# A change to a kernel

A Trainium2 kernel in raw Bass. Each change is traced through the code before it is run; then its result is given, and at the end why.

## The inputs

From the reference program:

~~~python
D_MODEL = 1024
BATCH = 1
SEQ = 256
DEPTH = 2
DH = 64
QBLK = 128
NSA_HEADS = 8
NSA_GROUPS = 2
NSA_R = NSA_HEADS // NSA_GROUPS
L_CMP = 32
D_CMP = 16
CMP_HIDDEN = 128
L_SLC = 64
N_SEL = 8
WINDOW = 512
MLA_HEADS = 4
MLA_NOPE = 64
MLA_ROPE = 32
MLA_V = 64
MLA_Q_LORA = 384
MLA_KV_LORA = 128
ROPE_THETA = 10000.0
FOX_HEADS = 4
XA_HEADS = 4
MEM_LEN = 256
D_FF = 4 * D_MODEL
T5_BUCKETS = 32
T5_MAX_DIST = 128
NSA_W = NSA_HEADS * DH
NSA_KV = NSA_GROUPS * DH
MLA_W = MLA_HEADS * MLA_V
FOX_W = FOX_HEADS * DH
XA_W = XA_HEADS * DH
IN_SIZES = (NSA_W, NSA_KV, NSA_KV, NSA_KV, NSA_KV, NSA_KV, NSA_KV, 3 * NSA_HEADS,
            MLA_Q_LORA, MLA_KV_LORA, MLA_ROPE,
            FOX_W, FOX_W, FOX_W, FOX_HEADS)
N_IN = sum(IN_SIZES)
DN_ALPHA = (2 * DEPTH) ** 0.25
DN_BETA = (8 * DEPTH) ** -0.25
LN_EPS = 1e-5
RMS_EPS = 1e-6
NEG = -1e30
FORCE = 1e4
BRANCH_W = D_MODEL // 2
N_BRANCHES = 3
POOL_WINDOWS = (2, 4, 8, 16)
POOL_GROUPS = 4
RET_HEADS = 4
RET_CHUNK = 128
def setup_inputs(seed=0):
    out = dict(first_inputs(seed))
    for name, value in second_inputs(seed + 1).items():
        if name != "x":
            out[name + "_2"] = value
    return out
def setup_inputs(seed=0):
    import zlib
    import numpy as np
    out = dict(_drawn_inputs(seed))
    spreads = {}
    factors = {'cmp_pe': 6.588,
     'mla_q_norm': 8.0,
     'mla_kv_norm': 8.0,
     'b_ada_2': 4.66,
     'pool_scale_2': 3.999,
     'ret_norm_g_2': 6.827,
     'rwkv_w2_2': 7.319,
     'rwkv_a0_2': 7.826,
     'rwkv_k_k_2': 3.738,
     'rwkv_k_a_2': 3.877,
     'rwkv_ln_w_2': 7.105,
     'rwkv_ln_b_2': 43.423}
    for name, (base, spread) in spreads.items():
        noise = np.random.default_rng([zlib.crc32(name.encode()), seed]).standard_normal(out[name].shape)
        drawn = base * np.exp(spread * noise) if base else spread * noise
        out[name] = __import__('jax').numpy.asarray(drawn.astype(out[name].dtype))
    for name, factor in factors.items():
        out[name] = (out[name] * factor).astype(out[name].dtype)
    return out
~~~

## The kernel

This version passes the check below. Parts that the changes do not touch are left out, as marked.

~~~python
import collections
from contextlib import ExitStack
import numpy as np
import concourse.bass as bass
from concourse import mybir
F32 = mybir.dt.float32
I32 = mybir.dt.int32
F32R = mybir.dt.float32r
ALU = mybir.AluOpType
ACT = mybir.ActivationFunctionType
AX = mybir.AxisListType.X
L = 2
# ... lines 13 to 18 left out
    table, at = {}, 0
# ... lines 20 to 34 left out
def piece_keys():
    keys = []
    for l in range(L):
# ... lines 38 to 57 left out
SECOND = """rw6 rw0 rw1 rw2 rw3 rw4 rw5 rq0 rq1 rk0 rk1 u0 u1 rv0 rv1 rg0 rg1 pg0 pg1
         wg0 wg1 h0_0 h0_1 h0_2 h0_3 h1_0 h1_1 h1_2 h1_3 h2_0 h2_1 h2_2 h2_3 bw0_0 bw0_1 bw1_0 bw1_1
         bw2_0 bw2_1 out0 out1 out2 out3"""
LATER = FIRST.replace("misc fq", "fq misc")
PLAN = [(l, key, NARROW.get(key, PW)) for parts in ((FIRST, LATER), (SECOND, SECOND)) for l in range(L)
# ... lines 63 to 88 left out
    def now(self):
        return self.sem, self.n
# ... lines 91 to 101 left out
        self.e, self.met = e, {}
    def wait_ge(self, sem, n):
        if self.met.get(id(sem), 0) < n:
            self.met[id(sem)] = n
            self.e.wait_ge(sem, n)
# ... lines 107 to 154 left out
class Mem:
    def __init__(self, nc, ctx):
# ... lines 157 to 171 left out
        self.x3 = v(x, t=2, c=1024)
        self.small = sb(ctx, "small", 160)
        self.adac = sb(ctx, "adac", 48)
        self.v2 = sb(ctx, "v2", L * V2N)
# ... lines 176 to 178 left out
        self.cst = v(sb(ctx, "cst", 36 * L), l=L, c=36)
        s1 = ExitStack()
        S = lambda n, c: sb(s1, n, c)
# ... lines 182 to 188 left out
        self.v1 = S("v1", L * V1N)
# ... lines 190 to 222 left out
        self.hs = hs = S("hs", 384)
        self.hk4 = v(hs[:, 0:64], g=2, n=32)
        self.hv4 = v(hs[:, 64:320], g=2, j=4, n=32)
# ... lines 226 to 244 left out
        S = lambda n, c: sb(s2, n, c)
# ... lines 246 to 257 left out
        self.bt = v(S("bt_", 1024), c=4, n=256)
        self.kt = v(S("kt_", 1024), c=4, n=256)
# ... lines 260 to 265 left out
        self.sc2 = S("sc2", 160)
# ... lines 267 to 274 left out
        self.fgr = self.AR.rearrange("p c n a k -> p (c n a k)")[:, 0:1024]
        self.A2 = [None] * L
        zs = [None] * L
        for l in range(L):
# ... lines 279 to 363 left out
class Engines:
    def __init__(self, nc, ctx, A, out):
# ... lines 366 to 369 left out
        self.scr = nc.dram_tensor("scr", (8, 512), F32, kind="Internal").ap()
        self.sems = {n: sem(n + "_done") for n in ("tensor", "vector", "scalar", "gpsimd")}
        arrivals = ["xT0", "xT1", "fq half", "cg", "c", "v2", "pos", "freq", "c1", "v1", "oh", "x", "memT", "late", "fg", "rows",
                    "c2", "v2b", "scr", "toep", "out0", "out1", "uq", "w1k", "w1v", "xk", "xv"] + [f"piece{i}" for i in range(RAW)] \
            + [f"ada{i}" for i in range(ADA_SLOTS)]
        self.sems |= {n: sem(n + "_here") for n in arrivals}
        self.at = collections.defaultdict(lambda: (None, 0))
# ... lines 377 to 388 left out
def tensor_program(w, K):
    e, M, P, ps, at, done = w.e, K.mem, K.tensor, K.psum, K.at, K.done
# ... lines 391 to 399 left out
    def weights(l, key):
        return K.part(PIECE[l, key])
# ... lines 402 to 448 left out
    def wide(l, name, key, j, xT, x_at, first=True, last=True, tiles=(0, 1)):
        kh, ch = j // 2, j % 2
        hl = [v(h, k=4, c=512) for h in weights(l, key)]
        for i in tiles:
            t = ps.take(w, name, i, ch, l, keep=True) if first and kh == 0 else ps[name, i, ch, l]
# ... lines 454 to 458 left out
            if last and kh == 1:
                m.then_inc(*P(name, i, ch, l))
                ps.give(name, i, ch, l)
# ... lines 462 to 488 left out
    def queries(l, u, j):
        kind, i, p = u
        h = pair_heads(u)[j]
        tok = slice(i * 128, (i + 1) * 128)
        if kind[0] == "n":
            r = slice(64 * (h // 4), 64 * (h // 4) + 64)
# ... lines 495 to 497 left out
        r = slice(64 * (h % 2), 64 * (h % 2) + 64)
# ... lines 499 to 520 left out
        nt, S = key_tiles(u), M.Sr[slot(l, u)]
# ... lines 522 to 564 left out
    def job1(l, name):
# ... lines 566 to 625 left out
        elif name == "kc":
# ... lines 627 to 629 left out
            w.wait_ge(*at["hs", 0, l])
# ... lines 631 to 635 left out
            w.wait_ge(*at["hs", 1, l])
            for g in range(2):
                last = mm(t[:, g * 256:(g + 1) * 256], M.hs[:, 64 + 128 * g:192 + 128 * g],
                          w2v.unsqueeze(1).to_broadcast([128, 4, 64]), True, True)
            last.then_inc(*P("vc", l))
    def cmp_scores(l, i):
# ... lines 642 to 646 left out
        for j in range(4):
            for g in range(2):
                r = slice(64 * g, 64 * g + 64)
# ... lines 650 to 741 left out
    def cross(l):
# ... lines 743 to 768 left out
        for ch in range(2):
            cross_out(l, 1, ch)
# ... lines 771 to 792 left out
    def cross_out(l, i, ch):
        hl = [v(h, k=2, c=1024) for h in weights(l, "xo")]
        w.wait_ge(*at["xOT", i, l])
        t = ps.take(w, "xo", i, ch, l)
        for k in range(2):
            low_half(l, "xo", k, 2)
            last = mm3(t[:, :], [h[:, k, i * 128:(i + 1) * 128] for h in M.A1],
                       [h[:, k, ch * 512:(ch + 1) * 512] for h in hl], k == 0, k == 1)
        last.then_inc(*P("xo", i, ch, l))
    def mlp(l):
# ... lines 803 to 808 left out
        if l < L - 1:
# ... lines 810 to 814 left out
    for l in range(L):
# ... lines 816 to 819 left out
    def heads_of(h):
        return slice(64 * h, 64 * h + 64)
    def half(r):
        return slice(64 * r, 64 * r + 64)
# ... lines 824 to 843 left out
    def prepare(l, jobs):
# ... lines 845 to 854 left out
        for j in (6, 0, 1, 2, 3, 4, 5):
            nch = 2 if j < 6 else 1
            gemmT(l, ("rw", j), f"rw{j}", X, ("X", "h", l), widths=(128,) * nch, ncol=128 * nch)
            if j == 4:
                t = ps.take(w, "ksum", l)
                w.wait_ge(*at["kk2", l])
                for c in range(4):
                    last = mm(t[0:8, 0:256], M.hsel[:, c, :], M.kt[:, c, :], c == 0, c == 3)
# ... lines 863 to 891 left out
        turn_heads(l, (("bN",), ("kN",)), [t[:, :, 0:128] for t in (M.bt, M.kt)])
# ... lines 893 to 933 left out
        for i in range(2):
            t = ps.take(w, "ret", i, l)
            for h in range(4):
                w.wait_ge(*at["ST", h, l])
                o, c = t[:, h * 128:(h + 1) * 128], slice(h * 128, (h + 1) * 128)
# ... lines 939 to 1005 left out
    def chunk(l, i, jobs):
        Z = M.Z[l]
        key_scores(l, i, "GB", M.bt, (0, 1))
        key_scores(l, i, "GB", M.bt, (2, 3))
        ts = halves("LM", i, l)
        for r, q, k in crossed(4):
            h, c, tok = half(r), 2 * q + k // 2, slice(64 * (k % 2), 64 * (k % 2) + 64)
            last = mm(ts[q][h, 64 * k:64 * k + 64], M.AR[h, c, i, 0, tok], M.bt[h, c, i * 128:(i + 1) * 128][:, tok], True, True)
        made(last, "LM", i, l)
        jobs.fill()
        for lv in range(1, 6):
# ... lines 1017 to 1036 left out
            if lv == 4:
                key_scores(l, i, "GK", M.kt, (0, 1))
                key_scores(l, i, "GK", M.kt, (2, 3))
# ... lines 1040 to 1091 left out
    for l in range(L):
# ... lines 1093 to 1107 left out
def vector_program(w, K):
    e, M, V, ps, at, done = w.e, K.mem, K.vector, K.psum, K.at, K.done
    X, x3, xh3, small, ui = M.X, M.x3, M.xh3, M.small, M.ui
# ... lines 1111 to 1113 left out
    def split_to(n, half=1):
        while state["split"] <= min(2 * n + half, 2 * len(PLAN) - 1):
            m, h = divmod(state["split"], 2)
            state["split"] += 1
            if not low_on_pool(m):
                raw, (hi, lo), c = K.raw(m), K.part(m), PLAN[m][2] // 2
# ... lines 1120 to 1127 left out
    def bank(*name):
        w.wait_ge(*done[name if len(name) > 1 else name[0]])
        return ps[name]
# ... lines 1131 to 1135 left out
    def residual(l, name, i, ch):
        o, t = x3[:, i, ch * 512:(ch + 1) * 512], bank(name, i, ch, l)
        e.scalar_tensor_tensor(out=o, in0=o, scalar=ALPHA, in1=t[:, :], op0=ALU.mult, op1=ALU.add).then_inc(*V())
        ps.free((name, i, ch, l), V.now())
        w.wait_ge(*V.now())
        stats(i, ch)
    def stats(i, ch):
        q = 64 + 24 * i + 6 * ch
        e.bn_stats(small[:, q:q + 6], x3[:, i, ch * 512:(ch + 1) * 512]).then_inc(*V())
# ... lines 1145 to 1150 left out
    def normalize(l, n, i):
# ... lines 1152 to 1155 left out
        if i:
# ... lines 1157 to 1161 left out
            e.tensor_scalar(xh3[:, 1, 0:512], x3[:, 1, 0:512], s[:, 26:27], s[:, 31:32], ALU.subtract,
                            ALU.mult).then_inc(*V("xh", 1, 0, name, l))
    def add_and_norm(l, name, n, following):
        for i in range(2):
            for ch in range(2):
                residual(l, name, i, ch)
                if i and ch == 0:
# ... lines 1169 to 1211 left out
    def column(table, u):
        p = u[2]
        c = slice(p, p + 5, 4) if u[0][0] == "n" else slice(2 * p, 2 * p + 2)
# ... lines 1215 to 1223 left out
    def soften(l, u):
# ... lines 1225 to 1233 left out
        S = M.Sr[slot(l, u)][:, :, 0:nk]
        scale = float(96 ** -0.5) if u[0] == "m" else 0.125
        e.scalar_tensor_tensor(out=S, in0=b, scalar=scale, in1=mask_of(u), op0=ALU.mult, op1=ALU.add).then_inc(*V())
# ... lines 1237 to 1239 left out
        e.tensor_reduce(column(M.nmv, u), S, AX, ALU.max, negate=True).then_inc(*V("max", u, l))
# ... lines 1241 to 1308 left out
    def cmp_hidden(l, s_):
        t = bank(f"h{s_}", l)
        ga, gb, bias = M.hs[:, 320:350], M.hs[:, 352:382], M.hs[:, 350:351]
# ... lines 1312 to 1323 left out
    def cmp_active(l, s_):
        ga, gb = M.hs[:, 320:350], M.hs[:, 352:382]
# ... lines 1326 to 1328 left out
        if s_ == 0:
            e.tensor_tensor(M.hk4[:, :, 0:15], v(gb, g=2, n=15), v(ga, g=2, n=15), ALU.mult).then_inc(*V("hs", 0, l))
        else:
            for g in range(2):
                e.tensor_tensor(M.hv4[:, g, :, 0:15], gb[:, 15 * g:15 * g + 15].unsqueeze(1).to_broadcast([128, 4, 15]),
                                ga[:, 15 * g:15 * g + 15].unsqueeze(1).to_broadcast([128, 4, 15]),
                                ALU.mult).then_inc(*V("hs", 1, l))
# ... lines 1336 to 1441 left out
        e.tensor_tensor(v(M.xtmp, h=8, d=64), v(t[:, :], h=8, d=64), ri.unsqueeze(2).to_broadcast([128, 8, 64]),
                        ALU.mult).then_inc(*V())
# ... lines 1444 to 1467 left out
    def mixer(l):
# ... lines 1469 to 1490 left out
        for bq in (2, 1, 0):
            for j in range(4):
# ... lines 1493 to 1499 left out
                else:
                    tmp = M.Pr[k % 2]
                    k += 1
                    e.scalar_tensor_tensor(out=tmp, in0=g, scalar=1.0, in1=t[:, :], op0=ALU.add, op1=ALU.mult).then_inc(*V())
                    ps.free((("br", bq, j), l), V.now())
                    w.wait_ge(*V.now())
                    e.tensor_tensor(m, m, tmp, ALU.add).then_inc(*V("merged", bq, j, l))
# ... lines 1507 to 1527 left out
    def cross(l):
# ... lines 1529 to 1544 left out
        for ch in range(2):
            residual(l, "xo", 0, ch)
# ... lines 1547 to 1556 left out
    def angles():
        small_, cs, tmp = small, M.cs, M.Pr[0]
# ... lines 1559 to 1562 left out
        ang, rr = v(tmp[:, 0:128], t=2, d=64), v(tmp[:, 128:256], t=2, d=64)
# ... lines 1564 to 1609 left out
    def mlp(l):
# ... lines 1611 to 1632 left out
        if l < L - 1:
# ... lines 1634 to 1636 left out
        for ch in range(2):
            residual(l, "dn", 0, ch)
# ... lines 1639 to 1646 left out
    def last_norm(l, i):
# ... lines 1648 to 1650 left out
        for h in range(2):
            c = slice(512 * h, 512 * h + 512)
            e.scalar_tensor_tensor(out=x3[:, i, c], in0=x3[:, i, c], scalar=small[:, 24 + 2 * i:25 + 2 * i], in1=M.rows[:, c],
# ... lines 1654 to 1656 left out
        for h in range(2):
            c = slice(512 * h, 512 * h + 512)
            w.wait_ge(*begun[h])
            e.scalar_tensor_tensor(out=x3[:, i, c], in0=x3[:, i, c], scalar=small[:, 30 + i:31 + i],
                                   in1=M.rows[:, 1024 + 512 * h:1536 + 512 * h], op0=ALU.mult, op1=ALU.add).then_inc(
                *V("x done", i, h, 0))
    def sum_squares(b, i):
        w.wait_ge(*at["squares", i, b])
        q = small[:, 36 + 2 * i:38 + 2 * i]
        e.scalar_tensor_tensor(out=M.sc2[:, 2 + i:3 + i], in0=q[:, 0:1], scalar=1e-6, in1=q[:, 1:2], op0=ALU.add,
                               op1=ALU.add).then_inc(*V("rvar", i, b))
    def scale_rows(b, i):
        w.wait_ge(*at["rrstd", i, b])
        e.tensor_scalar(M.Z[b].xs[:, i, 0:512], x3[:, i, 0:512], M.sc2[:, 4 + i:5 + i], None, ALU.mult).then_inc(
# ... lines 1671 to 1678 left out
    def low_of(b, i, q):
        n_ = slice(i * 128, (i + 1) * 128)
# ... lines 1681 to 1698 left out
    for l in range(L):
# ... lines 1700 to 1703 left out
    sc2 = M.sc2
# ... lines 1705 to 1746 left out
    def headnorm(banks, name, n, d, eps, dsts):
        nh = n * len(banks)
        st, mv = sc2[:, 48:48 + 6 * nh], sc2[:, 100:100 + 2 * nh]
        mv2 = mv.rearrange("p (h a) -> p h a", a=2)
        va, rv = sc2[:, 120:120 + nh], sc2[:, 130:130 + nh]
# ... lines 1752 to 1772 left out
    def prepare(l, jobs):
# ... lines 1774 to 1783 left out
        for j in (6, 0, 1, 2, 3, 4, 5):
# ... lines 1785 to 1797 left out
            if j in (2, 3):
                w.wait_ge(*V.now())
                for c in (2 * j - 4, 2 * j - 3):
                    e.tensor_scalar(M.bt[:, c, :], M.k4[:, c, :], second_vectors(l, "kk")[:, c:c + 1], None, ALU.mult).then_inc(
# ... lines 1802 to 1806 left out
        for cp in range(2):
            t = bank("kn", cp, l)
            o = M.bt[:, 2 * cp:2 * cp + 2, :]
# ... lines 1810 to 1814 left out
        lw, cu, aa, r4, k4, v4, ee, bt, kt = M.lw, M.cu, M.aa, M.r4, M.k4, M.v4, Z.ee, M.bt, M.kt
# ... lines 1816 to 1818 left out
        e.tensor_tensor(kt, bt, aa, ALU.mult).then_inc(*V("bt a", l))
        for c in range(4):
            for i in range(2):
                n_ = slice(i * 128, (i + 1) * 128)
# ... lines 1823 to 1826 left out
        sS, mid = sc2[:, 36:40], sc2[:, 40:48]
# ... lines 1828 to 1846 left out
        e.scalar_tensor_tensor(out=ar_a, in0=spl(lw), scalar=-1.0, in1=spl(bt), op0=ALU.mult, op1=ALU.mult).then_inc(*V("ar a", l))
        w.wait_ge(*at["e-", l])
        w.wait_ge(*V.now())
        e.tensor_tensor(bt, kt, ee, ALU.mult).then_inc(*V("b", l))
        w.wait_ge(*at["kd", l])
        w.wait_ge(*V.now())
        e.tensor_tensor(kt, k4, ee, ALU.mult).then_inc(*V("k", l))
# ... lines 1854 to 1916 left out
    def turn_y(l, i):
        n_ = slice(i * 128, (i + 1) * 128)
        w.wait_ge(*at["scaled", l])
        for q in range(2):
            t = bank("wT", q, i, l)
            e.tensor_tensor(M.bt[:, 2 * q:2 * q + 2, n_], v(t[:, 0:256], c=2, n=128), M.sgW[:, 2 * q:2 * q + 2, n_],
# ... lines 1923 to 1925 left out
        e.tensor_tensor(M.sgW[:, :, n_], M.bt[:, :, n_], M.bon[:, :, n_], ALU.add).then_inc(*V("oW", i, l))
    def rwkv_low(l, i):
        n_ = slice(i * 128, (i + 1) * 128)
# ... lines 1929 to 1935 left out
    def chunk(l, i, jobs):
# ... lines 1937 to 1943 left out
        else:
            w.wait_ge(*done["chunk", 0, l])
            w.wait_ge(*V.now())
        key_scores(l, i, "GB", Z.GB)
        for q in range(2):
            keep_where(lev(M.sl), Z.LM[:, 4 * q:4 * q + 4, :], part("LM", q, i, l)).then_inc(*V())
            ps.free(("LM", q, i, l), V.now())
        w.wait_ge(*V.now())
        for q in range(2):
            gs = slice(4 * q, 4 * q + 4)
            e.tensor_tensor(Z.MM[:, gs, 0, :], Z.GBd[:, gs, 0:64], lev(M.lev[:, 0, :]), ALU.mult).then_inc(*V())
            e.tensor_tensor(Z.MM[:, gs, 1, :], Z.LM[:, gs, :], lev(M.lev1t), ALU.mult).then_inc(*V("MM", q, 0, i, l))
        jobs.fill()
        for lv in range(1, 6):
            for q in range(2):
                t = part("t1", q, lv, i, l)
                if lv > 1:
                    w.wait_ge(*done["mm", 1, lv - 1, i, l])
                e.tensor_tensor(Z.T1[:, 4 * q:4 * q + 4, :], t, lev(M.lev[:, lv, :]), ALU.mult).then_inc(*V("T1", q, lv, i, l))
                ps.free(("t1", q, lv, i, l), V.now())
            if lv == 5:
                if i == 0:
                    w.wait_ge(*at["GK zero", l])
                key_scores(l, i, "GK", Z.GK)
            jobs.fill()
            for q in range(2):
                t = v(bank("mm", q, lv, i, l)[:, :], g=4, a=2, k=64)
                m = Z.MM[:, 4 * q:4 * q + 4]
                if lv < 5:
                    e.tensor_tensor(m, m, t, ALU.add).then_inc(*V("MM", q, lv, i, l))
                else:
                    e.tensor_tensor(m[:, :, 0, :], m[:, :, 0, :], t[:, :, 0, :], ALU.add).then_inc(*V("MM", q, lv, i, l))
                ps.free(("mm", q, lv, i, l), V.now())
            if (i, lv) == (0, 1):
                gate_affine(l)
            if (i, lv) == (1, 2):
                turn_y(l, 0)
            if (i, lv) == (1, 3):
                rwkv_low(l, 0)
            if lv < 5:
                jobs.fill()
        cols = lambda name, q, *rest: v(bank(name, q, *rest)[:, 0:128], c=2, d=64)
        for q in range(2):
            t = v(bank("W", q, i, l)[:, 0:256], c=2, s=2, d=64)
            e.tensor_copy(Z.Wn[:, 2 * q:2 * q + 2], t).then_inc(*V("Wn", 0, i, l))
            ps.free(("W", q, i, l), V.now())
        jobs.fill()
        solved(l, i, 0)
        jobs.fill()
        for q in range(2):
            o = Z.Wn[:, 2 * q:2 * q + 2, 1, :]
            e.tensor_tensor(o, o, cols("C", q, i, l), ALU.add).then_inc(*V("Wn", 1, i, l))
            ps.free(("C", q, i, l), V.now())
        jobs.fill()
        solved(l, i, 1)
        if i == 0:
            w.wait_ge(*at["sS", l])
            for q in range(2):
                t = bank("S1", q, l)
                e.tensor_tensor(M.S1[:, 2 * q:2 * q + 2, :], v(t[:, 0:128], c=2, d=64),
                                sc2[:, 36 + 2 * q:38 + 2 * q].unsqueeze(2).to_broadcast([128, 2, 64]), ALU.mult).then_inc(*V("S1", l))
                ps.free(("S1", q, l), V.now())
        w.wait_ge(*done["chunk", i, l])
# ... lines 2007 to 2025 stand in the diff
        for i in range(2):
            chunk(l, i, jobs)
        turn_y(l, 1)
        V.mark("v", "end2", l)
        rwkv_low(l, 1)
        V.mark("A2", l, 0)
        V.mark("A2", l, 1)
        jobs.rest()
        for j in range(4):
            merge(l, 2, j)
            if j == 1:
                split_to(PIECE[l, "out1"])
        for j in range(4):
# ... lines 2039 to 2056 stand in the diff
    state = {"split": 0}
    def act(o, a, f, **k):
        return e.activation(o, a, f, **k)
    def copy(o, a):
        return e.activation(o, a, ACT.Copy)
    def split_to(n, half=1):
        while state["split"] <= min(2 * n + half, 2 * len(PLAN) - 1):
            m, h = divmod(state["split"], 2)
            state["split"] += 1
            raw, hi, c = K.raw(m), K.part(m)[0], PLAN[m][2] // 2
            w.wait_ge(*at["fq half" if (m, h) == (PIECE[0, "fq"], 0) else ("piece", m)])
            if m >= SPLIT and h == 0:
                w.wait_ge(*done["piece", m - SPLIT])
            copy(hi[:, h * c:h * c + c], raw[:, h * c:h * c + c]).then_inc(*S("hi", m, h))
    def use(l, key):
        split_to(ahead(PIECE[l, key]))
    def use_half(l, name):
        key, m = name.split(".")
        split_to(PIECE[l, key] + 1 + int(m))
    def bank(*name):
        w.wait_ge(*done[name if len(name) > 1 else name[0]])
        return ps[name]
    def copy_out(l, name, dst, src):
        copy(dst, src).then_inc(*S(name, l))
        ps.free((name, l), S.now())
    def layernorm(l, n):
        name = f"ln{n}"
        if n == 0:
            w.wait_ge(*done["OT", 3, l])
        else:
            w.wait_ge(*done["T", f"ln{n - 1}", l, 3])
            w.wait_ge(*at["x", f"ln{n - 1}", l])
        for i, h in ((0, 0), (0, 1), (1, 1)):
            c = slice(512 * h, 512 * h + 512)
            w.wait_ge(*at["shift", name, i, l])
            act(xh3[:, i, c], x3[:, i, c], ACT.Identity, scale=small[:, 30 + i:31 + i], bias=small[:, i:i + 1]).then_inc(
                *S("xh", i, h, name, l))
    def turned(src, dst, g, b, raws):
        def take(c):
            t = bank(*src, c // 2)
            raw = v(raws[c // 2], c=2, n=256)
            for m in range(2):
                act(raw[:, m, :], t[:, m * 256:(m + 1) * 256], ACT.Identity, scale=g[:, c + m:c + m + 1],
                    bias=b[:, c + m:c + m + 1]).then_inc(*S())
            ps.free((*src, c // 2), S.now())
        def high(c):
            if c % 4:
                w.wait_ge(*S.now())
            else:
                w.wait_ge(*at[("Xraw",) + dst + (c // 2,)])
            copy(X[0][:, c:c + 2, :], v(raws[c // 2], c=2, n=256)).then_inc(*S(*(("Xhi",) + dst + (c // 2,))))
        take(2)
        high(0)
        high(2)
        take(6)
        high(4)
        high(6)
    def norm_turned(l, n):
        lo = V1N * l
        g = M.v1[:, lo + V1O["lng"][0] + 8 * n:lo + V1O["lng"][0] + 8 * n + 8]
        b = M.v1[:, lo + V1O["lnb"][0] + 8 * n:lo + V1O["lnb"][0] + 8 * n + 8]
        w.wait_ge(*at["v1"])
        turned(("T", f"ln{n}", l), ("X", f"ln{n}", l), g, b, M.raws + M.Pr[0:2])
    def turned_weights(l, u):
# ... lines 2121 to 2152 left out
    def small_gates(l):
        az = v(small[:, 48:56], t=2, h=4)
        w.wait_ge(*at["absz", l])
        act(az, az, ACT.Exp, scale=-1.0).then_inc(*S())
# ... lines 2157 to 2160 left out
        act(M.gt, M.misc[:, :, 32:56], ACT.Tanh, scale=0.5).then_inc(*S("tanh gt", l))
    spans = ((0, 384, 384), (384, 512, 128))
    def latent_squares(l):
        w.wait_ge(*at["cq0", l])
        w.wait_ge(*at["cq1", l])
        for i in range(2):
            for m, (a, b, n) in enumerate(spans):
                act(M.xtmp[:, a:b], M.cq[:, i, a:b], ACT.Square, scale=float(n ** -0.5),
                    accum_out=small[:, 32 + 2 * i + m:33 + 2 * i + m]).then_inc(*S("sumsq", l))
                w.wait_ge(*S.now())
    def latent_rows(l):
        w.wait_ge(*at["crstd", l])
        for i in range(2):
            for m, (a, b, n) in enumerate(spans):
                act(M.cq[:, i, a:b], M.cq[:, i, a:b], ACT.Copy, scale=small[:, 36 + 2 * i + m:37 + 2 * i + m]).then_inc(
                    *S("cn", l))
    def job1(l, name):
# ... lines 2178 to 2191 left out
        elif "." in name:
            use_half(l, name)
            if name[0] == "g" and name[5] == "1":
                key, b, j = name[0:4], int(name[1]), int(name[3])
                act(M.gates1[:, b, 2 * j:2 * j + 2, :], v(bank(key, l)[:, :], c=2, n=256), ACT.Tanh, scale=0.5).then_inc(
# ... lines 2197 to 2200 left out
        elif name in ("h0", "h1"):
            gb = M.hs[:, 352:382]
            w.wait_ge(*at["gelu in", int(name[1]), l])
            act(gb, gb, ACT.Tanh, scale=0.7978845608028654).then_inc(*S("gelu tanh", int(name[1]), l))
# ... lines 2205 to 2244 left out
        latent_squares(l)
        attention(l, "n")
        attention(l, "m")
        turn_out(l, 4)
        use(l, "br3")
        use(l, "br2")
        w.wait_ge(*done["g2_3", l])
        merged_high(l, 0)
        use(l, "br0")
        merged_high(l, 1)
        merged_high(l, 2)
        use(l, "br1")
        merged_high(l, 3)
        for j in range(4):
            use(l, f"mix{j}")
    def merged_high(l, j):
        w.wait_ge(*at["merged", 0, j, l])
        copy(X[0][:, 2 * j:2 * j + 2, :], M.mg[:, 2 * j:2 * j + 2, :]).then_inc(*S("mghi", l, j))
    def cross(l):
        split_to(PIECE[l, "xq"])
        layernorm(l, 0)
        norm_turned(l, 0)
        copy_out(l, "xk", M.xk, v(bank("xk", l)[:, :], c=2, n=256))
        use(l, "xq")
        act(M.xq, v(bank("xq", l)[:, :], c=2, n=256), ACT.Copy, scale=0.125).then_inc(*S("xq", l))
        ps.free(("xq", l), S.now())
        split_to(PIECE[l, "up0"])
        u = attention_units("x")
        for k in range(3):
            exponentials(l, u[k])
        turned_weights(l, u[1])
        exponentials(l, u[3])
        turned_cross(l, 0)
        turned_weights(l, u[3])
        turned_cross(l, 1)
        layernorm(l, 1)
        norm_turned(l, 1)
    def turned_cross(l, i):
        copy(M.A1[0][:, 0:2, i * 128:(i + 1) * 128], v(bank("xOT", i, l)[:, 0:256], c=2, n=128)).then_inc(*S("xOThi", i, l))
    def mlp(l):
        for g in range(4):
            for j in range(4 * g, 4 * g + 4):
                use(l, f"up{j}")
                t = bank(("up", j), l)
                hv = v(M.raws[j % 2], c=2, n=256)
                if j >= 2:
                    w.wait_ge(*at["h", l, (j - 2) // 4, (j - 2) % 4])
                act(hv, v(t[:, :], c=2, n=256), ACT.Relu).then_inc(*S("relu", j, l))
                if j == 0:
                    w.wait_ge(*at["c", l])
                    for h in range(2):
                        act(M.Sr[h].rearrange("p j k -> p (j k)"), M.crow[:, 512 * h:512 * h + 512], ACT.Tanh,
                            scale=0.5).then_inc(*S("tanh c", l))
                ps.free((("up", j), l), S.now())
                w.wait_ge(*at["square", j, l])
                copy(M.A1[0][:, 2 * (j % 4):2 * (j % 4) + 2, :], hv).then_inc(*S("hhi", j, l))
            for j in range(4):
                use(l, f"dn{j}_{g}")
                if (l, g, j) == (0, 1, 0):
                    w.wait_ge(*at["angles"])
                    act(M.cs[:, 1], v(M.Pr[0][:, 0:128], t=2, d=64), ACT.Sin).then_inc(*S())
                    w.wait_ge(*at["turned angles"])
                    act(M.cs[:, 0], v(M.Pr[0][:, 128:256], t=2, d=64), ACT.Sin).then_inc(*S("cs"))
        if l < L - 1:
# ... lines 2309 to 2316 stand in the diff
                accum_out=small[:, 36 + 2 * i + h:37 + 2 * i + h]).then_inc(*S("squares", i, b))
    def scale_rows(b, i):
        w.wait_ge(*at["rrstd", i, b])
        act(M.Z[b].xs[:, i, 512:1024], x3[:, i, 512:1024], ACT.Copy, scale=M.sc2[:, 4 + i:5 + i]).then_inc(*S("xs", i, 1, b))
    def modulate(b, i):
        c_ = M.cst[:, b, :]
        w.wait_ge(*at["cst", b])
        t, raw = bank("T", "h", b, i, 1), v(M.Z[b].turn[2 * i + 1], c=4, n=128)
        for c in range(4):
            act(raw[:, c, :], t[:, c * 128:(c + 1) * 128], ACT.Identity, scale=c_[:, 12 + c:13 + c],
                bias=c_[:, 4 + c:5 + c]).then_inc(*S("Xraw", "h", b, i, 1))
        ps.free(("T", "h", b, i, 1), S.now())
    def high_of(b, i, q):
        w.wait_ge(*(at["Xraw", "h", b, i, q]))
        copy(X[0][:, 4 * q:4 * q + 4, i * 128:(i + 1) * 128], v(M.Z[b].turn[2 * i + q], c=4, n=128)).then_inc(
            *S("Xhi", "h", b, i, q))
    def enter(b):
        if b:
            squares(b, 0)
            split_to(PIECE[b, "rw6"])
        else:
            split_to(PIECE[b, "rw6"])
            squares(b, 0)
        scale_rows(b, 0)
        split_to(PIECE[b, "rw0"])
        modulate(b, 0)
        squares(b, 1)
        high_of(b, 0, 0)
        scale_rows(b, 1)
        high_of(b, 0, 1)
        modulate(b, 1)
        for q in range(2):
            high_of(b, 1, q)
    for j in range(4):
        if j == 2:
            split_to(PIECE[0, "fq"], 0)
        w.wait_ge(*at[f"xT{j // 2}"])
        copy(X[0][:, 2 * j:2 * j + 2, :], M.xTr[:, 2 * j:2 * j + 2, :]).then_inc(*S("Xhi", "in", j))
    for l in range(L):
        mixer(l)
        cross(l)
        mlp(l)
    S.mark("s", "first block")
    def begins(what, l):
        w.wait_ge(*done[what, l])
        for q in "vg":
            w.wait_ge(*at[q, what, l])
    def job2(l, name):
        if name[0] == "h":
            use_half(l, name)
            if name[5] == "1":
                b, j, key = int(name[1]), int(name[3]), name[0:4]
                t = bank(key, l)
                begins("ph3", l)
                act(M.gates2[:, b, 2 * j:2 * j + 2, :], v(t[:, :], c=2, n=256), ACT.Tanh, scale=0.5).then_inc(*S("gates2", l))
                ps.free((key, l), S.now())
        elif name == "pr":
            w.wait_ge(*done["X read", l])
            w.wait_ge(*at["oP", l])
            for q in range(2):
                copy(X[0][:, 2 * q:2 * q + 2, :], M.sgP[:, 2 * q:2 * q + 2, :]).then_inc(*S("PRhi", q, l))
            w.wait_ge(*at["oR", l])
            for q in range(2):
                copy(X[0][:, 4 + 2 * q:6 + 2 * q, :], M.sgR[:, 2 * q:2 * q + 2, :]).then_inc(*S("PRhi", 2 + q, l))
        elif name[0:2] == "bw":
            use_half(l, name)
        elif name[0:2] in ("rg", "pg", "wg"):
# ... lines 2384 to 2387 left out
            act(o, v(t[:, :], c=2, n=256), ACT.Tanh, scale=0.5).then_inc(*S("silu", name, l))
# ... lines 2389 to 2393 left out
    def prepare(l, jobs):
# ... lines 2395 to 2400 left out
        for j in (6, 0, 1, 2, 3, 4, 5):
            nch = 2 if j < 6 else 1
            use(l, f"rw{j}")
            if j == 4:
                w.wait_ge(*at["kk", l])
                act(M.kt, M.bt, ACT.Square).then_inc(*S("kk2", l))
# ... lines 2407 to 2418 left out
        for cp in range(2):
            for n, dst, hb in (("lw", M.lw, c_[:, 24:28]), ("aa", M.aa, c_[:, 28:32])):
                t = bank(n, cp, l)
                for m in range(2):
                    c = 2 * cp + m
                    act(dst[:, c, :], t[:, m * 256:(m + 1) * 256], ACT.Tanh, scale=0.5, bias=hb[:, c:c + 1]).then_inc(
# ... lines 2425 to 2429 left out
        sS, ee = M.sc2[:, 36:40], Z.ee
# ... lines 2431 to 2433 left out
        act(ee, M.cu, ACT.Exp).then_inc(*S("e+", l))
        jobs.fill()
        split_to(PIECE[l, "rv0"])
        w.wait_ge(*at["ar r", l])
        act(ee, M.cu, ACT.Exp, scale=-1.0).then_inc(*S("e-", l))
        w.wait_ge(*at["lw in", l])
        act(M.lw, M.lw, ACT.Exp).then_inc(*S("e lw", l))
        for _ in range(3):
            jobs.fill()
        S.mark("s", "ph2", l)
        for i in range(2):
            copy(M.vN[:, i, :], bank("vN", i, l)[:, :]).then_inc(*S("vN", i, l))
            ps.free(("vN", i, l), S.now())
        for n, dst in (("bN", M.bN), ("kN", M.kN)):
            copy(dst, bank(n, l)[:, :]).then_inc(*S(n, l))
            ps.free((n, l), S.now())
        jobs.fill()
        jobs.need("u1")
        begins("ph2", l)
        copy(Z.dT[:, 0:2, :], v(bank("pool", 0, l)[:, :], c=2, n=256)).then_inc(*S("dT", 0, l))
        ps.free(("pool", 0, l), S.now())
        for i in range(2):
            copy(Z.qTr[:, :, i * 128:(i + 1) * 128], v(bank("qT", i, l)[:, :], h=4, n=128)).then_inc(*S("qT", i, l))
            ps.free(("qT", i, l), S.now())
        jobs.fill()
        jobs.fill()
        w.wait_ge(*at["rot", l])
        for hf in range(2):
            copy(M.grow[:, hf * 512:(hf + 1) * 512], bank("grow", hf, l)[:, :]).then_inc(*S("grow", l))
            ps.free(("grow", hf, l), S.now())
        jobs.need("rv1")
        jobs.fill()
        jobs.fill()
        jobs.need("rg0", "rg1", "pg0", "pg1")
        S.mark("s", "ph3", l)
    def rwkv_high(l, i):
        n_ = slice(i * 128, (i + 1) * 128)
        w.wait_ge(*at["oW", i, l])
        copy(M.A2[l][0][:, :, n_], M.sgW[:, :, n_]).then_inc(*S("A2hi", i, l))
    for l in range(L):
        lnw = V2N * l + V2O["lnw"][0]
        jobs = Jobs(jobs2(), lambda name: job2(l, name))
        prepare(l, jobs)
        for i in range(2):
            for n in range(SLOTS):
                jobs.fill()
                if (i, n) == (0, 3):
                    w.wait_ge(*at["gated", l])
                    for c in range(4):
                        act(M.sgW[:, c, :], M.sgW[:, c, :], ACT.Copy, scale=M.v2[:, lnw + c:lnw + c + 1]).then_inc(*S("scaled", l))
                if (i, n) == (1, 5):
                    rwkv_high(l, 0)
        jobs.fill()
        rwkv_high(l, 1)
        S.mark("s", "end2", l)
        jobs.rest()
        for hf in range(2):
            split_to(PIECE[l, f"bw2_{hf}"])
            for j in (2 * hf, 2 * hf + 1):
                w.wait_ge(*at["merged2", 2, j, l])
                w.wait_ge(*done["PR read", l])
                copy(X[0][:, 2 * j:2 * j + 2, :], v(M.mgx[j], c=2, n=256)).then_inc(*S("mghi2", l, j))
            if hf == 0:
# ... lines 2497 to 2504 stand in the diff
    state = {"split": 0}
    def split_to(n):
        while state["split"] <= min(n, len(PLAN) - 1):
            m = state["split"]
            state["split"] += 1
            if low_on_pool(m):
                raw, (hi, lo), c = K.raw(m), K.part(m), PLAN[m][2] // 2
                for h in range(2):
                    w.wait_ge(*at["hi", m, h])
                    for a in range(h * c, h * c + c, 512):
                        o = slice(a, min(a + 512, h * c + c))
                        e.tensor_tensor(lo[:, o], raw[:, o], f32(hi[:, o]), ALU.subtract).then_inc(*G("low", m, h))
    def use(l, key):
        split_to(ahead(PIECE[l, key]))
    def use_half(l, name):
        key, m = name.split(".")
        split_to(PIECE[l, key] + 1 + int(m))
    def root(o, a, n):
        return e.tensor_tensor(o, a, M.negh.to_broadcast([128, n]), ALU.pow)
    def load_rows(l, n):
        e.dma_start(M.rows.rearrange("p (a c) -> p a c", a=2), A["lnrow"][l, n].partition_broadcast(128)).then_inc(
            *here["rows"]("rows", n, l))
    def job1(l, name):
        key = PROJ_T.get(name) or PROJ_N.get(name) or name
        if "." in name:
            use_half(l, name)
        elif (l, key) in PIECE:
            use(l, key)
    def layernorm(l, n):
        for i in range(2):
            w.wait_ge(*at["var", f"ln{n}", i, l])
            root(small[:, 30 + i:31 + i], small[:, 28 + i:29 + i], 1).then_inc(*G("rstd", f"ln{n}", i, l))
    def norm_rows(l, n):
        w.wait_ge(*((at["low", PIECE[l, "xo"], 1], at["ada sum", l, ADA - 1])[n] if n < 2 else at["low", PIECE[l + 1, "fv"], 1]))
        w.wait_ge(*at["rows", n, l])
        for i in range(2):
            w.wait_ge(*at["xh", i, 1, f"ln{n}", l])
            for h in range(2):
                c = slice(512 * h, 512 * h + 512)
                e.tensor_tensor(x3[:, i, c], xh3[:, i, c], M.rows[:, c], ALU.mult).then_inc(*G())
                w.wait_ge(*G.now())
                e.tensor_tensor(x3[:, i, c], x3[:, i, c], M.rows[:, 1024 + 512 * h:1536 + 512 * h],
                                ALU.add).then_inc(*G("x", f"ln{n}", l))
        if n < 2:
            w.wait_ge(*G.now())
            load_rows(l, n + 1)
    def mixer(l):
        steps = fills(l)
        if l:
            w.wait_ge(*at["o", "n", 1, l - 1])
            w.wait_ge(*done["OT", 3, l - 1])
        e.memset(M.hs, 0.0).then_inc(*G())
        e.memset(M.Pc, 0.0).then_inc(*G("zeroed", l))
        w.wait_ge(*at["v1"])
        w.wait_ge(*G.now())
        e.memset(M.dup[:, :, 2, :], 0.0).then_inc(*G())
        w.wait_ge(*G.now())
        for s_ in range(2):
            at_ = V1N * l + V1O["pe"][0] + 16 * s_
            e.tensor_copy(M.dup[:, s_, 2, 0:32:2], M.v1[:, at_:at_ + 16]).then_inc(*G("pe", l))
        if l == 0:
            w.wait_ge(*at["table"])
            e.dma_start(K.scr, M.hid[0:8, 1024:1536]).then_inc(*here["scr"]("scr"))
            w.wait_ge(*at["scr"])
            row = K.scr[0, 0:256]
# ... lines 2570 to 2587 left out
    for l in range(L):
# ... lines 2589 to 2593 left out
        if l < L - 1:
            layernorm(l, 2)
            norm_rows(l, 2)
    def row_scale(b, i):
        w.wait_ge(*at["rvar", i, b])
        root(M.sc2[:, 4 + i:5 + i], M.sc2[:, 2 + i:3 + i], 1).then_inc(*G("rrstd", i, b))
    def last_scale(i):
        w.wait_ge(*at["var", "ln2", i, L - 1])
        root(small[:, 30 + i:31 + i], small[:, 28 + i:29 + i], 1).then_inc(*G("rstd", "ln2", i, L - 1))
# ... lines 2603 to 2632 left out
    def headnorm(nh, *name):
        w.wait_ge(*at["hvar", *name])
        root(sc2[:, 130:130 + nh], sc2[:, 120:120 + nh], nh).then_inc(*G("hrstd", *name))
    for l in range(L):
# ... lines 2637 to 2656 left out
        w.wait_ge(*at["bt a", l])
# ... lines 2658 to 2696 left out
    for i in range(2):
        row_scale(L, i)
def sync_program(w, K):
    e, M, at, done, A, here = w.e, K.mem, K.at, K.done, K.A, K.here
    state = {"piece": 0}
    def load_to(n):
        while state["piece"] <= min(n, len(PLAN) - 1):
            m = state["piece"]
            state["piece"] += 1
            if m >= RAW:
                w.wait_ge(*at["low", m - RAW, 1])
            l, key, width = PLAN[m]
            a = PW // 2 if m == PIECE[0, "fq"] else 0
            e.dma_start(K.raw(m)[:, a:width], A["w"][PK[l, key], :, a:width]).then_inc(*here[f"piece{m % RAW}"]("piece", m))
    def load(name, dst, src, *step):
        e.dma_start(dst, src).then_inc(*here[name](*(step or (name,))))
    def load_ada(l, t):
        load(f"ada{t % ADA_SLOTS}", M.ada[t % ADA_SLOTS], A["ada"][l, t], "ada", l, t)
    load("xT0", M.xTr[:, 0:4, :], A["xT"][:, 0:4, :])
    load_to(0)
    load("fq half", K.raw(PIECE[0, "fq"])[:, 0:PW // 2], A["w"][PK[0, "fq"], :, 0:PW // 2])
    load("xT1", M.xTr[:, 4:8, :], A["xT"][:, 4:8, :])
    load_to(2)
    load("cg", M.cg, A["cg"])
    load("v2", M.v2, A["v2"])
    load("pos", M.posi.bitcast(I32), A["pos"])
    load("freq", M.freq, A["c2"][:, C2O["freq"][0]:C2O["freq"][1]])
    load("c1", M.c1, A["c1"])
    load("oh", M.hid[:, 0:648], A["oh"])
    for l in range(L):
        load_to(PIECE[l, "fv"] + 2)
        if l == 0:
            w.wait_ge(*at["X", "in", 3])
        else:
            w.wait_ge(*done["piece", PIECE[l - 1, "dn3_3"]])
        load("w1k", M.w1k, A["w1"][l, 0], "w1k", l)
        load("uq", M.uq, A["uq"][l], "uq", l)
        load("w1v", M.w1v, A["w1"][l, 1], "w1v", l)
        if l == 0:
            load("x", M.x3, A["x"])
        load_to(PIECE[l, "mix3"])
        w.wait_ge(*at["merged", l])
        load("memT", M.memT, A["memT"], "memT", l)
        for n, dst in (("xk", M.xkw), ("xv", M.xvw)):
            load(n, dst, v(A["w"][PK[l, n]], k=8, n=256), n + "w", l)
        load_to(PIECE[l, "xo"])
        load("c", M.crow, A["c"].partition_broadcast(128), "c", l)
        for t in range(2):
            load_ada(l, t)
        load_to(PIECE[l, "up0"])
        w.wait_ge(*done["xv", 1, l])
        for t in range(2, 8):
            load_ada(l, t)
        for t in range(16):
            load_to(PIECE[l, "up0"] + t + 6)
            w.wait_ge(*at["ada sum", l, t])
            load_ada(l, t + 8)
    for l in range(L):
        load_to(PIECE[l, "rv1"] + 3)
        for n in ("ar a", "e-", "kd", "bt a"):
            w.wait_ge(*at[n, l])
        load("late", M.late, A["c2"][:, C2O["dm"][0]:C2N], "late", l)
    load_to(PIECE[L - 1, "out2"])
    w.wait_ge(*done["end2", L - 1])
    w.wait_ge(*at["v", "end2", L - 1])
# ... lines 2762 to 2771 stand in the diff
        for program in (tensor_program, vector_program, scalar_program, gpsimd_program, sync_program):
            program(Port(Count()), K)
        K.at, K.done = ({k: a for k, a in t.items() if a[0] is not None} for t in (K.at, K.done))
        K.restart()
        block = ctx.enter_context(nc.Block())
        @block.tensor
        def _(e):
            tensor_program(Port(e), K)
        @block.vector
        def _(e):
            vector_program(Port(e), K)
        @block.scalar
        def _(e):
            scalar_program(Port(e), K)
        @block.gpsimd
        def _(e):
            gpsimd_program(Port(e), K)
        @block.sync
        def _(e):
            sync_program(Port(e), K)
def constants():
    f = np.float32
    P = 128
    p = np.arange(P)
    cg = np.zeros((P, CGN), f)
    def put(arr, table, name, val):
        arr[:, table[name][0]:table[name][1]] = np.asarray(val, f).reshape(val.shape[0], -1) if hasattr(val, "shape") else val
    incl = (p[:, None] <= p[None, :]).astype(f)
    strict = (p[:, None] < p[None, :]).astype(f)
    put(cg, CGO, "ident", np.eye(P, dtype=f))
    put(cg, CGO, "blk", (p[:, None] // 64 == p[None, :] // 64).astype(f))
    put(cg, CGO, "ui", np.concatenate([incl, np.ones((P, P), f)], 1))
    put(cg, CGO, "hsel", np.stack([p[:, None] // 64 + 2 * c == np.arange(8)[None, :] for c in range(4)], 1).astype(f))
    put(cg, CGO, "negh", -0.5)
    put(cg, CGO, "one", 1.0)
    put(cg, CGO, "valid", np.stack([p >= 31, p >= 0], 1).astype(f))
    c1 = np.zeros((P, C1N), f)
    cm = np.zeros((P, 256), f)
    cm[:, 128:] = np.where(p[None, :] > p[:, None], f(NEG), f(0))
    put(c1, C1O, "cm", cm)
    bdm = np.zeros((4, 32, 4, 64), f)
    for j in range(4):
        bdm[j, :15, j, :] = 1
    put(c1, C1O, "bdm", bdm.reshape(P, 256))
    pos = np.arange(256, dtype=f)
    inv = (f(10000.0) ** (-np.arange(16, dtype=f) / f(16))).astype(f)
    ang = (pos[:, None] * inv[None, :]).astype(f)
    nat = lambda a: a.reshape(2, P, -1).transpose(1, 0, 2).reshape(P, -1)
    put(c1, C1O, "rcos", nat(np.cos(ang)))
    put(c1, C1O, "rsin", nat(np.sin(ang)))
    oh = np.zeros((P, 648), f)
    for j in range(511):
        d = 255 - 0 - j
        d = 255 - j
        if d < 0:
            oh[32, j] = NEG
        else:
            if d < 16:
                bk = d
            else:
                bk = min(31, 16 + int(np.float32(np.log(np.float32(d) / np.float32(16))) / np.float32(np.log(8.0)) * np.float32(16)))
            oh[bk, j] = 1.0
    oh[32, 512:520] = 1.0
# ... lines 2835 to 2862 left out
        M = ((j[:, None] <= i[None, :]) & (j[:, None] > i[None, :] - w)) / np.minimum(i + 1, w)[None, :] \
# ... lines 2864 to 2870 left out
def host_layout(I):
# ... lines 2872 to 2881 left out
    nq, nkc, nvc, nks, nvs, nkw, nvw, ng, cq, ckv, kr, fq, fk, fv, ff = [slice(o[i], o[i + 1]) for i in range(15)]
    r = np.cumsum([0, 512, 512, 512, 512, 512, 512, 1664, 512, 3072])
    v1 = np.zeros((128, L, V1N), f)
    v2 = np.zeros((128, L, V2N), f)
    v2b = np.zeros((L, 128, 1024), f)
    uq, w1, ada = np.zeros((L, 128, 1664), f), np.zeros((L, 2, 128, PW), f), np.zeros((L, ADA, 128, 1024), f)
    cat = lambda *a: np.concatenate(a, axis=1)
    for l in range(L):
# ... lines 2890 to 2910 left out
        for j in range(4):
            r_, c_ = slice(512 * (j // 2), 512 * (j // 2) + 512), slice(512 * (j % 2), 512 * (j % 2) + 512)
# ... lines 2913 to 2979 left out
~~~

## The check

Each version is built for the chip and then run in the instruction-level simulator with its race detector on. The run must end, and the outputs must be finite and agree with the reference within bounds. A version can fail by a data race, a semaphore race, a deadlock, NaN or inf, wrong values, a read of memory that it has not written, or a refusal by the build. The simulator fills memory that was never written with NaN and refuses most reads of bytes that still belong to an earlier tile.

## Change 1, to the kernel above

~~~diff
--- before.py
+++ after.py
@@ -2007,19 +2007,21 @@
         headnorm([("y", q, i, l) for q in range(2)], ("y", i, l), 4, 64, 64e-5,
                  [v((M.bN, M.kN)[i][:, 256 * q:256 * q + 256], h=4, d=64) for q in range(2)]).then_inc(*V("yW", i, l))
         jobs.fill()
+    def spare(i, ch):
+        return (M.bt, M.kt)[ch].rearrange("p c n -> p (c n)")[:, 512 * i:512 * i + 512]
     def combine(l, i, ch):
-        t, tmp = bank("out", i, ch, l), (M.bt, M.kt)[ch].rearrange("p c n -> p (c n)")[:, 512 * i:512 * i + 512]
+        t, tmp = bank("out", i, ch, l), spare(i, ch)
         w.wait_ge(*at["grow", l])
         e.tensor_tensor(tmp, t[:, :], M.grow[:, ch * 512:(ch + 1) * 512], ALU.mult).then_inc(*V())
         ps.free(("out", i, ch, l), V.now())
         o = x3[:, i, ch * 512:(ch + 1) * 512]
         w.wait_ge(*V.now())
         e.tensor_tensor(o, o, tmp, ALU.add).then_inc(*V("x done", i, ch, l + 1))
-    def finish(i):
-        w.wait_ge(*at["rrstd", i, L])
+    def gain(i, ch):
         w.wait_ge(*at["fg"])
-        e.scalar_tensor_tensor(out=x3[:, i, :], in0=x3[:, i, :], scalar=sc2[:, 4 + i:5 + i], in1=M.fgr, op0=ALU.mult,
-                               op1=ALU.mult).then_inc(*V("out", i))
+        w.wait_ge(*V.now())
+        e.tensor_tensor(spare(i, ch), x3[:, i, ch * 512:(ch + 1) * 512], M.fgr[:, ch * 512:(ch + 1) * 512],
+                        ALU.mult).then_inc(*V("gained", i, ch))
     for l in range(L):
         jobs = Jobs(jobs2(), lambda name: job2(l, name))
         prepare(l, jobs)
@@ -2039,18 +2041,22 @@
             use(l, f"out{j}")
         for ch in range(2):
             combine(l, 0, ch)
+            if l == L - 1:
+                gain(0, ch)
         sum_squares(l + 1, 0)
         if l < L - 1:
             scale_rows(l + 1, 0)
             split_to(PIECE[l + 1, "rw6"])
         combine(l, 1, 0)
         if l == L - 1:
-            finish(0)
+            gain(1, 0)
         combine(l, 1, 1)
         if l < L - 1:
             enter(l + 1)
+    gain(1, 1)
     sum_squares(L, 1)
-    finish(1)
+    w.wait_ge(*at["rrstd", 1, L])
+    e.tensor_scalar(x3[:, 1, 0:512], spare(1, 0), sc2[:, 5:6], None, ALU.mult).then_inc(*V("out", 1, 0))
 def scalar_program(w, K):
     e, M, S, ps, at, done = w.e, K.mem, K.scalar, K.psum, K.at, K.done
     X, x3, xh3, small = M.X, M.x3, M.xh3, M.small
@@ -2309,8 +2315,8 @@
             split_to(PIECE[l + 1, "fq"])
             layernorm(l, 2)
             norm_turned(l, 2)
-    def squares(b, i):
-        for h in range(2):
+    def squares(b, i, hs=(0, 1)):
+        for h in hs:
             c = slice(512 * h, 512 * h + 512)
             w.wait_ge(*at["x done", i, h, b])
             act(M.mt[:, c] if b else xh3[:, i, c], x3[:, i, c], ACT.Square, scale=1 / 32,
@@ -2497,8 +2503,18 @@
                 split_to(PIECE[l, "out1"])
         for j in range(4):
             use(l, f"out{j}")
-    for i in range(2):
-        squares(L, i)
+    def finish(i, ch):
+        o = x3[:, i, ch * 512:(ch + 1) * 512]
+        w.wait_ge(*at["gained", i, ch])
+        w.wait_ge(*at["rrstd", i, L])
+        act(o, (M.bt, M.kt)[ch].rearrange("p c n -> p (c n)")[:, 512 * i:512 * i + 512], ACT.Copy,
+            scale=M.sc2[:, 4 + i:5 + i]).then_inc(*S("out", i, ch))
+    squares(L, 0)
+    squares(L, 1, (0,))
+    finish(0, 0)
+    finish(0, 1)
+    squares(L, 1, (1,))
+    finish(1, 1)
 def gpsimd_program(w, K):
     e, M, G, ps, at, done, A, here = w.e, K.mem, K.gpsimd, K.psum, K.at, K.done, K.A, K.here
     x3, xh3, small, sc2 = M.x3, M.xh3, M.small, M.sc2
@@ -2762,10 +2778,13 @@
     load("fg", M.fgr, A["fg"].partition_broadcast(128))
     load_to(len(PLAN))
     for i in range(2):
-        w.wait_ge(*at["out", i])
-        load(f"out{i}", K.out[:, i, :], M.x3[:, i, :])
-    for n in ("scr", "out0", "out1"):
-        w.wait_ge(*at[n])
+        for ch in range(2):
+            c = slice(512 * ch, 512 * ch + 512)
+            w.wait_ge(*at["out", i, ch])
+            load(f"out{i}", K.out[:, i, c], M.x3[:, i, c], f"out{i}", ch)
+    w.wait_ge(*at["scr"])
+    for i in range(2):
+        w.wait_ge(*at[f"out{i}", 1])
 def build(nc, A, out):
     with ExitStack() as ctx:
         K = Engines(nc, ctx, A, out)
~~~

### Trace

1. The diff in order.
- Vector: `spare(i, ch)` names half `i` of `M.bt` (ch 0) or `M.kt` (ch 1). `combine` uses it with the same slice as before.
- Vector: `finish(i)` is removed, with its waits on `rrstd` and `fg`. `gain(i, ch)` is added. It writes x3 times `M.fgr` into `spare` and records "gained".
- Vector tail: gains come after each last-layer combine, then `sum_squares(L, 1)`, a wait on rrstd 1, and a `tensor_scalar` into `x3[:, 1, 0:512]`, recorded "out",1,0.
- Scalar: `squares` takes `hs`. A new `finish(i, ch)` runs for (0,0), (0,1), (1,1), and `squares(L, 1)` is split around it.
- Sync: four half-row output DMAs replace two, on semaphores out0 and out1, with final waits on `at[f"out{i}", 1]`.

2. Slices. `M.bt` and `M.kt` are [128, 4, 256], so 1024 columns flat.
- spare(0,0) = bt[0:512], spare(1,0) = bt[512:1024].
- spare(0,1) = kt[0:512], spare(1,1) = kt[512:1024].
The four are disjoint and in bounds, and each is the tmp its own combine used. Nothing new is allocated.

3. Could `gain` overwrite tmp while combine's add still reads it, or read x3 before the add lands? The Trainium skill's VectorE page says a same-engine read after write needs a semaphore. `combine` ends with `.then_inc(*V("x done", i, ch, l + 1))`, and `gain` has `w.wait_ge(*V.now())` before its multiply. That wait covers the add, so both the x3 read and the spare rewrite are ordered.

4. Does a later combine touch a gained value? After gain(0,0) in bt[0:512], combine(0,1) writes kt[0:512], combine(1,0) writes bt[512:1024] and combine(1,1) writes kt[512:1024]. No gained half is rewritten. Block L-1 is the last, so no further `prepare` writes bt or kt.

5. Who fills `M.fgr`? Sync waits on `done["end2", L - 1]` and `at["v", "end2", L - 1]`, then loads "fg". Vector marks "end2" before the merges and combines, and `gain` waits on `at["fg"]`. The first gain now comes before `sum_squares(L, 0)`, earlier than the old finish(0). Can that lock? Before fg, sync needs only `load_to(PIECE[L - 1, "out2"])` and the end2 marks. The former waits on lows of earlier pieces, and vector's splits through `use(l, f"out{j}")` come before combine(0,0). After fg, `load_to(len(PLAN))` waits on no gain. No cycle forms.

6. Waits by hand across vector, scalar and pool for the last block.
- Vector: combine 00, gain 00, combine 01, gain 01, then `sum_squares(L, 0)` waits for scalar's squares 0.
- Scalar: `squares(L, 0)` needs x done 00 and 01, both issued.
- Pool: row_scale(L,0) follows rvar 0 and gives rrstd 0.
- Vector: combine 10, gain 10, combine 11, gain 11.
- Scalar: squares(1, h=0) needs x done 10. finish 00 and 01 need gained 00, 01 and rrstd 0. squares(1, h=1) needs x done 11.
- Vector: `sum_squares(L, 1)` waits on squares 1.
- Pool gives rrstd 1. Scalar finish 11 and the vector `tensor_scalar` proceed.
Vector's wait on squares 1 lies behind finish 00 and 01 on scalar, but these need only gained 00, 01 and rrstd 0, which follow from work vector issued before that wait, so every wait is met.

7. Does splitting `squares(L, 1)` leave the "squares",1,L name at a partial value? Both increments carry the same key, and reading code such as `cn` and `hs` relies on the last increment under a repeated key. The count pass completes over all programs before emission, and vector is emitted before scalar, so vector sees the h=1 value. finish 00 and 01 increment between the two, which only raises that value. The reads of small[38:40] thus follow both accumulators.

8. Writes over x3. finish(0, ch) overwrites what gain(0, ch) and squares(0, ch) read. "gained" covers the first. rrstd 0 comes from rvar 0, which waited for squares 0, and covers the second. finish(1,1) holds likewise by gained 11 and rrstd 1. The vector `tensor_scalar` overwrites x3[:,1,0:512], read by squares(1, h=0) and gain 10. Vector waited for squares 1 in `sum_squares`, and for gain 10 by `w.wait_ge(*V.now())` in combine(1,1) and gain(1,1).

9. Does the `tensor_scalar` read spare(1,0) before gain 10 landed? It needs a vector wait at or beyond gain 10's increment. combine(1,1) has `w.wait_ge(*V.now())` after its multiply, and gain(1,1) waits again after the add. Both counts lie above gain 10's. Its scalar operand `sc2[:, 5:6]` is pool's output under rrstd 1, waited just before.

10. Scratch `M.mt`. squares(L,0,h) and squares(L,1,h) write the same mt columns. The second waits on x done 1h, issued after vector waited for squares 0, so the writes are ordered. The declaration of `mt` is left out. An alias with bt[0:512] or kt[0:512] would be newly exposed, because gained values live there during squares. The printed allocations `S("bt_", 1024)` and `S("kt_", 1024)` are their own buffers, and nothing printed ties mt to them.

11. Operands. ACT Copy with a [128,1] scale is the form `scale_rows` uses. The values are SBUF, 512 columns wide. `tensor_scalar` with a [P,1] scalar is legal on VectorE. Its two SBUF inputs start at partition 0, as do those of `gain`, so the quadrant hazard does not arise.

12. Output semaphores. out0 receives 16 from ch 0 and 16 from ch 1, perhaps in flight together. The Trainium skill's DMA page warns that a partial count on a shared semaphore identifies neither transfer. Is a partial count waited on? Step names are ("out0", 0) and ("out0", 1); only the second is waited, at 32, the whole total. It can be met only when both have landed. Each DMA waits on its own "out",i,ch: scalar for three, vector for (1,0). The names match, and no printed wait uses the old `at["out", i]`.

13. Values. The result is (x · g) · rstd instead of (x · rstd) · g, a rounding difference only. All four halves are scaled exactly once: 00, 01, 11 on scalar, 10 on vector.

14. Weighing. The riskiest new access is the late read of spare(1,0) by the vector `tensor_scalar`, closed by `w.wait_ge(*V.now())` in gain(1,1). The shared out semaphores close at the full 32. The remaining doubt is the unseen placement of mt. The forecast is a pass.

Verdict before the run: it passes the check (chance of passing: 90 in 100).

### Result

The version passed the check. It also gave the right result on a Trainium2 chip.

## Why change 1 passed

A near version failed with a semaphore race:

~~~text
SemaphoreRace: SP (I-19301) waits for semaphore $124 out0_here >= 16, which can be met by SP (I-19291) (incremented it to 16) and also by SP (I-19293) (incremented it to 32): on hardware the wait may pass after either.
~~~

From that version to this one:

~~~diff
--- before.py
+++ after.py
@@ -2785,6 +2785,5 @@
     w.wait_ge(*at["scr"])
     for i in range(2):
-        for ch in range(2):
-            w.wait_ge(*at[f"out{i}", ch])
+        w.wait_ge(*at[f"out{i}", 1])
 def build(nc, A, out):
     with ExitStack() as ctx:
~~~

The change puts two output DMAs on one semaphore: for each `i`, both `ch` transfers use `load(f"out{i}", ..., f"out{i}", ch)`, 16 increments each, 32 in all, with nothing ordering the second behind the first. The easiest break is therefore the closing waits. This version waits only on `at[f"out{i}", 1]`, the full total, which is met only when both transfers have landed.

The near version looped `w.wait_ge(*at[f"out{i}", ch])`, so it also waited for out0 at 16. The message shows that wait can be met by SP (I-19291) or SP (I-19293), which are likely the ch 0 and ch 1 stores of row half 0. The rule comes from the message, and the Trainium skill's DMA page supports it: two DMAs in flight on one semaphore can fill each other's count, and only the full total says all has landed.

The new gains hold as well. `gain` waits on `V.now()` after the add, the scalar `finish` waits on "gained" and "rrstd", and the final `tensor_scalar` reads `spare(1, 0)` after the wait in `gain(1, 1)`.

The trace in hindsight. The forecast was right. Step 12 decided it: it found both transfers on out0, asked whether a partial count is waited on, and closed it at 32. Steps 3, 8 and 9 close the ordering of the spare halves and x3 by printed waits. Step 10 rested on left-out lines, the declaration of `mt`; the run reported no race there, which settles that doubt for the simulator, and the chip run gave the right result. Step 7 relied on how a repeated key resolves, which lies in left-out bookkeeping; the pass is consistent with the last increment. Step 5's claim about the pieces before "fg" also leans on left-out splits, and the run ended.

To carry over. When one DMA is split into several on the same semaphore, check that every wait on it asks for the full total of the transfers in flight, not an intermediate multiple of 16, unless the later transfers are ordered after that wait or after the completion of the transfers it counts.
